# A change to a kernel

A Trainium2 kernel in Tile. Each change is traced through the code before it is run; then its result is given, and at the end why.

## The inputs

From the reference program:

~~~python
D_MODEL = 1024
BATCH = 1
SEQ = 512
DEPTH = 2
GRID_W = 64
CTX_LEN = 256
N_MIXERS = 2
N_CONV_LAYERS = (DEPTH + N_MIXERS - 1) // N_MIXERS
N_ATTN_LAYERS = DEPTH // N_MIXERS
HEAD_DIM = 128
N_HEADS = D_MODEL // HEAD_DIM
N_KV_HEADS = N_HEADS // 4
GQA_GROUP = N_HEADS // N_KV_HEADS
QKV_DIM = (N_HEADS + 2 * N_KV_HEADS) * HEAD_DIM
ROPE_THETA = 10000.0
ROPE_FREQS = HEAD_DIM // 4
Q_BLOCK = 128
D_FF = 2816
CONV_WIDTH = 3
N_SUBLAYERS = 3
N_MOD = 3
NORM_EPS = 1e-6
MACARON_WEIGHT = 0.5
kernel_name = "hybrid_conv_gqa_macaron_dit"
_drawn_inputs = setup_inputs
def setup_inputs(seed: int = 0) -> dict:
    key = jax.random.key(seed)
    ks = jax.random.split(key, 20)
    d, f = D_MODEL, D_FF
    nrm = jax.random.normal
    return {
        "x": nrm(ks[0], (BATCH, SEQ, d), jnp.float32),
        "c": nrm(ks[1], (BATCH, d), jnp.float32),
        "ctx": nrm(ks[2], (BATCH, CTX_LEN, d), jnp.float32),
        "c_ctx": nrm(ks[3], (d,), jnp.float32),
        "ada_w": nrm(ks[4], (DEPTH, d, N_SUBLAYERS * N_MOD * d), jnp.float32) * (0.5 * d ** -0.5),
        "ada_b": nrm(ks[5], (DEPTH, N_SUBLAYERS * N_MOD * d), jnp.float32) * 0.02,
        "norm_g": 1.0 + 0.02 * nrm(ks[6], (DEPTH, N_SUBLAYERS, d), jnp.float32),
        "final_g": 1.0 + 0.02 * nrm(ks[7], (d,), jnp.float32),
        "ffn_w_in": nrm(ks[8], (DEPTH, 2, d, 2 * f), jnp.float32) * d ** -0.5,
        "ffn_w_out": nrm(ks[9], (DEPTH, 2, f, d), jnp.float32) * f ** -0.5,
        "conv_w_in": nrm(ks[10], (N_CONV_LAYERS, d, 3 * d), jnp.float32) * d ** -0.5,
        "conv_w": nrm(ks[11], (N_CONV_LAYERS, CONV_WIDTH, d), jnp.float32) * CONV_WIDTH ** -0.5,
        "conv_w_out": nrm(ks[12], (N_CONV_LAYERS, d, d), jnp.float32) * d ** -0.5,
        "attn_w_qkv": nrm(ks[13], (N_ATTN_LAYERS, d, QKV_DIM), jnp.float32) * d ** -0.5,
        "attn_q_g": 1.0 + 0.02 * nrm(ks[14], (N_ATTN_LAYERS, HEAD_DIM), jnp.float32),
        "attn_k_g": 1.0 + 0.02 * nrm(ks[15], (N_ATTN_LAYERS, HEAD_DIM), jnp.float32),
        "attn_w_o": nrm(ks[16], (N_ATTN_LAYERS, N_HEADS * HEAD_DIM, d), jnp.float32) * (N_HEADS * HEAD_DIM) ** -0.5,
    }
def setup_inputs(seed=0):
    import zlib
    import numpy as np
    out = dict(_drawn_inputs(seed))
    spreads = {}
    factors = {'ctx': 5.278, 'norm_g': 4.064, 'final_g': 2.861, 'attn_q_g': 8.0, 'attn_k_g': 8.0}
    for name, (base, spread) in spreads.items():
        noise = np.random.default_rng([zlib.crc32(name.encode()), seed]).standard_normal(out[name].shape)
        drawn = base * np.exp(spread * noise) if base else spread * noise
        out[name] = __import__('jax').numpy.asarray(drawn.astype(out[name].dtype))
    for name, factor in factors.items():
        out[name] = (out[name] * factor).astype(out[name].dtype)
    return out
~~~

## The kernel

This version passes the check below.

~~~python
import numpy as np
from contextlib import ExitStack, contextmanager
import concourse.bass as bass
import concourse.tile as tile
from concourse import mybir
from concourse._compat import with_exitstack
from concourse.masks import make_identity
F32 = mybir.dt.float32
F32R = mybir.dt.float32r
BF16 = mybir.dt.bfloat16
AF = mybir.ActivationFunctionType
ALU = mybir.AluOpType
AX = mybir.AxisListType
PSUM = bass.MemoryType.PSUM
P = 128
D = 1024
KC = D // P
F = 2816
FC = F // P
NL = 512
NX = 256
NT = NL + NX
HEADS = 8
KVH = 2
HD = 128
EPS = 1e-6
GRID_W = 64
ROPE_THETA = 10000.0
NF = HD // 4
FFN_PARTS = (5, 5, 4, 4, 4)
CONV_PARTS = (4, 4)
ATTN_PARTS = (4, 4)
LAT, CTX = 0, 1
BOTH = ((LAT, 0, NL), (CTX, NL, NX))
HALVES = ((LAT, 0, NL // 2), (LAT, NL // 2, NL // 2))
ORDERED = {mybir.EngineType.PE, mybir.EngineType.SP}
BOOT_ORDERED = {mybir.EngineType.DVE, mybir.EngineType.Activation}
EARLY = ((0, 4), (0, 5))
VECTORS = (("cvec", 2 * KC), ("ada_b", 18 * KC), ("norm_g", 6 * KC), ("final_g", KC), ("conv_w", 3 * KC), ("attn_q_g", 2), ("attn_k_g", 2))
LN_EXP = "natural_log_exp_and_others"
@with_exitstack
def backbone(ctx: ExitStack, tc: tile.TileContext, a: dict, out: bass.AP):
    nc = tc.nc
    act, dve, pe = nc.scalar, nc.vector, nc.tensor
    const = ctx.enter_context(tc.tile_pool(name="const", bufs=1))
    xp = ctx.enter_context(tc.tile_pool(name="xp", bufs=1))
    tmp = ctx.enter_context(tc.tile_pool(name="tmp", bufs=4))
    wp = ctx.enter_context(tc.tile_pool(name="wp", bufs=3))
    def ctile(name, shape, dt=F32):
        return const.tile(shape, dt, name=name, tag=name)
    bank = {}
    @contextmanager
    def psum(**tags):
        with ExitStack() as st:
            for tag, n in tags.items():
                pool = st.enter_context(tc.tile_pool(name=f"ps{tag}", bufs=n, space=PSUM))
                for t in tag:
                    bank[t] = pool, tag
            yield
    def ptile(name, shape=(P, 512)):
        pool, tag = bank[name]
        return pool.tile(list(shape), F32, name=f"ps_{name}", tag=tag)
    packed = ctile("packed", [P, sum(n for _, n in VECTORS)])
    nc.sync.dma_start(packed, a["vectors"])
    vec, at = {}, 0
    for name, n in VECTORS:
        vec[name] = packed[:, at : at + n]
        at += n
    cvec = vec["cvec"].rearrange("p (k v) -> p k v", v=2)
    ada_b = vec["ada_b"].rearrange("p (i m k) -> p i m k", i=2, k=KC)
    norm_g = vec["norm_g"].rearrange("p (i s k) -> p i s k", i=2, k=KC)
    fin_g = vec["final_g"]
    conv_k = vec["conv_w"].rearrange("p (w k) -> p w k", k=KC)
    q_g, k_g = vec["attn_q_g"], vec["attn_k_g"]
    ones_r = ctile("ones_r", [P, P], F32R)
    dve.memset(ones_r.bitcast(F32), 1.0)
    pick = ctile("pick", [P, 2 * HEADS], F32R)
    dve.memset(pick.bitcast(F32), 0.0)
    dve.memset(pick[:, HEADS : HEADS + 1].bitcast(F32), 1.0)
    ones_f = ctile("ones_f", [P, 1])
    dve.memset(ones_f, 1.0)
    ones_b = ctile("ones_b", [P, 1], BF16)
    dve.memset(ones_b, 1.0)
    eps_t = {}
    for dim in (D, HD):
        eps_t[dim] = ctile(f"eps{dim}", [P, 1])
        dve.memset(eps_t[dim], EPS * dim / P)
    ident = ctile("ident", [P, P])
    make_identity(nc, ident)
    mods = [ctile(f"mods{i}", [P, 9, KC, 2]) for i in range(2)]
    scl = ctile("scl", [P, KC, 2])
    gat = ctile("gat", [P, KC, 2])
    stream = []
    def out_items(w, k0, npart):
        per = 4 if 4 * npart <= 2 * KC else 2
        for m0 in range(0, KC, per):
            stream.append((w[:, m0 : m0 + per, k0 : k0 + npart, :], per, npart))
    def w_list():
        for i in range(2):
            for s in range(3):
                if s == 1 and i == 0:
                    j0 = 0
                    for npart in CONV_PARTS:
                        for j in range(j0, j0 + npart):
                            stream.append((a["conv_w_in"][j][:, 0:2], 2, KC))
                            stream.append((a["conv_w_in"][j][:, 2:3], 1, KC))
                        out_items(a["conv_w_out"], j0, npart)
                        j0 += npart
                elif s == 1:
                    for t in range(6):
                        stream.append((a["attn_w_qkv"][t], 2, KC))
                    for h0 in (0, 4):
                        out_items(a["attn_w_o"], h0, 4)
                else:
                    b = 2 * i + (s // 2)
                    f0 = 0
                    for npart in FFN_PARTS:
                        for f in range(f0, f0 + npart):
                            stream.append((a["ffn_w_in"][b, f], 2, KC))
                        out_items(a["ffn_w_out"][b], f0, npart)
                        f0 += npart
    w_list()
    prepped = []
    def w_prep(n):
        src, nu, kc = stream[n]
        raw = wp.tile([P, 2 * D], F32, name=f"raw{n}", tag="raw", bufs=2)
        raw = raw[:, : nu * kc * P].rearrange("p (u k c) -> p u k c", u=nu, c=P)
        nc.sync.dma_start(raw, src)
        units, todo = [], []
        cuts = [slice(0, 4), slice(4, 8)] if n == 0 else [slice(0, kc)]
        per = KC // kc
        for u0 in range(0, nu, per):
            w = min(per, nu - u0)
            th, tl = (wp.tile([P, D], F32R, name=f"w{z}{n}_{u0}", tag="w" + z, bufs=6) for z in "hl")
            th, tl = (t[:, : w * kc * P].rearrange("p (u k c) -> p u k c", u=w, c=P) for t in (th, tl))
            units += [(th[:, u], tl[:, u]) for u in range(w)]
            todo += [(th[:, :, ks], tl[:, :, ks], raw[:, u0 : u0 + w, ks]) for ks in cuts]
        prepped.append(units)
        for t in todo[:: len(cuts)]:
            split(*t)
        return [t for n, t in enumerate(todo) if n % len(cuts)]
    nused = [0]
    def w_ahead(k):
        while len(prepped) < min(nused[0] + k, len(stream)):
            w_prep(len(prepped))
    def w_get(ahead=2):
        w_ahead(ahead)
        units = prepped[nused[0]]
        prepped[nused[0]] = None
        nused[0] += 1
        return units
    def split(dsth, dstl, src):
        act.activation(dsth, src, AF.Copy)
        dve.tensor_tensor(out=dstl, in0=src, in1=dsth.bitcast(F32), op=ALU.subtract)
    silu_c = ctile("silu_c", [P, KC, 2])
    ada_tasks = []
    ada_done = set()
    def ada_setup():
        act.activation(silu_c, cvec, AF.Sigmoid)
        dve.tensor_mul(silu_c, silu_c, cvec)
    def ada_put(i, hm, src_ps, vs):
        ks = slice(4 * (hm % 2), 4 * (hm % 2) + 4)
        for v in vs:
            dve.tensor_tensor(out=mods[i][:, hm // 2, ks, v], in0=src_ps[:, :, v], in1=ada_b[:, i, hm // 2, ks], op=ALU.add)
        ada_done.add((i, hm))
    boot_slots = [0]
    def ada_load(gp, i, hm):
        loaded = []
        for k in range(KC):
            n = boot_slots[0] % 10
            boot_slots[0] += 1
            w = gp.tile([P, 512], F32, name=f"adw{hm}_{k}", tag=f"g{'hl'[n % 2]}{n // 2}")
            nc.sync.dma_start(w, a["ada_w"][i, hm, :, k, :])
            loaded.append(w)
        return loaded
    def ada_direct(i, hm, loaded):
        ps = ptile("B")
        for k, w in enumerate(loaded):
            pe.matmul(ps[:2, :], silu_c[:, k, :], w, start=(k == 0), stop=(k == KC - 1))
            yield
        row = tmp.tile([P, NL], F32, name=f"adr{hm}", tag="t")
        act.activation(row[:2, :512], ps[:2, :], AF.Copy)
        pt = ptile("S", (P, 4, 2))
        for j in range(4):
            pe.transpose(pt[:, j, :], row[:2, j * P : (j + 1) * P], ident[:2, :2])
        ada_put(i, hm, pt, range(2))
    def ada_add(acc, w, k, v, first):
        if first:
            dve.tensor_scalar_mul(acc, w, silu_c[:, k, v : v + 1])
        else:
            dve.scalar_tensor_tensor(out=acc, in0=w, scalar=silu_c[:, k, v : v + 1], in1=acc, op0=ALU.mult, op1=ALU.add)
    def ada_split(i, hm, loaded):
        acc = apool.tile([P, 2, 512], F32, name=f"acc{i}_{hm}", tag="acc")
        for v in range(2):
            for k, w in enumerate(loaded):
                ada_add(acc[:, v, :], w, k, v, k == 0)
                yield
            pt = ptile("S", (P, 4, 2))
            for j in range(4):
                pe.matmul(pt[:, j, v : v + 1], acc[:, v, j * P : (j + 1) * P], ones_f, start=True, stop=True)
            ada_put(i, hm, pt, [v])
            yield
    def ada_task(i, hm, nv):
        st = {}
        def step(q):
            def run():
                if q == 0:
                    st["acc"] = apool.tile([P, 2, 512], F32, name=f"acc{i}_{hm}", tag="acc")
                acc = st["acc"]
                w = apool.tile([P, 2, 512], F32, name=f"aw{i}_{hm}_{q}", tag="aw", bufs=2)
                (nc.sync if (i, hm) in EARLY else nc.scalar).dma_start(w, a["ada_w"][i, hm, :, 2 * q : 2 * q + 2, :])
                for k in range(2):
                    for v in range(nv):
                        ada_add(acc[:, v, :], w[:, k, :], 2 * q + k, v, q == 0 and k == 0)
            return run
        def cut(v):
            acc = st["acc"][:, v, :]
            st["pieces"] = []
            for n in range(3):
                pc = apool.tile([P, 512], BF16, name=f"pc{i}_{hm}_{v}_{n}", tag=f"pc{n}")
                st["pieces"].append(pc)
                act.activation(pc, acc, AF.Copy)
                if n < 2:
                    dve.tensor_tensor(out=acc, in0=acc, in1=pc, op=ALU.subtract)
        def fin(v):
            if v == 0:
                st["pt"] = ptile("S", (P, 4, 2))
            for j in range(4):
                for n, pc in enumerate(st["pieces"]):
                    pe.matmul(st["pt"][:, j, v : v + 1], pc[:, j * P : (j + 1) * P], ones_b, start=(n == 0), stop=(n == 2))
        steps = [(False, step(q)) for q in range(3)]
        steps.append((False, lambda: (step(3)(), cut(0))))
        if nv == 1:
            steps.append((True, lambda: (fin(0), ada_put(i, hm, st["pt"], range(1)))))
        else:
            steps.append((True, lambda: (fin(0), cut(1))))
            steps.append((True, lambda: (fin(1), ada_put(i, hm, st["pt"], range(2)))))
        return steps
    def bg(n=1):
        for q in range(n):
            if ada_tasks and not (q and ada_tasks[0][0]):
                ada_tasks.pop(0)[1]()
    def mod_groups(i, m):
        return 1 if (i == 1 and m >= 5) else 2
    def ada_need(i, m):
        while not {(i, 2 * m), (i, 2 * m + 1)} <= ada_done:
            ada_tasks.pop(0)[1]()
    x_lat = xp.tile([P, KC, NL], F32, name="xl", tag="xl")
    xl = [x_lat[:, m, :] for m in range(KC)]
    ssq = xp.tile([P, NT], F32, name="ssq", tag="ssq")
    xc = [xp.tile([P, NX], F32, name=f"xc{m}", tag=f"xc{m}") for m in range(KC)]
    hh, hl = [None] * KC, [None] * KC
    def xs(m, off, n):
        return xl[m][:, off : off + n] if off < NL else xc[m]
    def sq_add(m, off, n):
        sl = ssq[:, off : off + n]
        if m == 0:
            act.activation(sl, xs(m, off, n), AF.Square)
        else:
            t = tmp.tile([P, NL], F32, name="sq", tag="t")
            act.activation(t[:, :n], xs(m, off, n), AF.Square)
            dve.tensor_add(sl, sl, t[:, :n])
    def preload_ln_exp():
        tc.keep_in_program_order(act.preload_act_table_set(LN_EXP))
    def rsqrt(r, ps, rows, n, dim):
        y = tmp.tile([P, NL], F32, name="y", tag="t")[:rows, :n]
        act.activation(y, ps, AF.Ln, scale=1.0 / dim)
        act.activation(y, y, AF.Exp, scale=-0.5)
        dve.tensor_mul(r, y, y)
        dve.scalar_tensor_tensor(out=r, in0=ps, scalar=-0.5 / dim, in1=r, op0=ALU.mult, op1=ALU.mult)
        dve.scalar_tensor_tensor(out=r, in0=r, scalar=1.5, in1=y, op0=ALU.add, op1=ALU.mult)
    def parts_of(src, n, dim):
        th = tmp.tile([P, NL], F32R, name="th", tag="th", bufs=1)[:, :n]
        tl = tmp.tile([P, NL], F32R, name="tl", tag="tl", bufs=1)[:, :n]
        act.activation(th, src, AF.Identity, bias=eps_t[dim])
        dve.scalar_tensor_tensor(out=tl, in0=src, scalar=eps_t[dim], in1=th.bitcast(F32), op0=ALU.add, op1=ALU.subtract)
        return th, tl
    def rstd_of(th, tl, n, dim, r):
        ps = ptile("S")[:, :n]
        pe.matmul(ps, ones_r, th, start=True, stop=False)
        pe.matmul(ps, ones_r, tl, start=False, stop=True)
        rsqrt(r, ps, P, n, dim)
    def scale_vec(i, s, ks=slice(0, KC)):
        for v in range(mod_groups(i, 3 * s + 1)):
            dve.scalar_tensor_tensor(out=scl[:, ks, v], in0=mods[i][:, 3 * s + 1, ks, v], scalar=1.0, in1=norm_g[:, i, s, ks], op0=ALU.add, op1=ALU.mult)
    def gate_vec(i, s, half):
        ada_need(i, 3 * s + 2)
        nv = mod_groups(i, 3 * s + 2)
        dve.tensor_scalar_mul(gat[:, :, :nv], mods[i][:, 3 * s + 2, :, :nv], 0.5 if half else 1.0)
    def norm_parts(grp):
        v, off, n = grp
        return parts_of(ssq[:, off : off + n], n, D)
    def norm_rstd(grp, th, tl):
        v, off, n = grp
        r = tmp.tile([P, NL], F32, name="r", tag="r", bufs=2)[:, :n]
        rstd_of(th, tl, n, D, r)
        return r
    def scaled(grp, r, m):
        v, off, n = grp
        t = tmp.tile([P, NL], F32, name="t", tag="t")[:, :n]
        dve.scalar_tensor_tensor(out=t, in0=xs(m, off, n), scalar=scl[:, m, v : v + 1], in1=r, op0=ALU.mult, op1=ALU.mult)
        return t
    def norm_mod(i, s, grp, r, ks=range(KC), ts={}):
        v, off, n = grp
        def low(m, t, hs):
            dve.scalar_tensor_tensor(out=hl[m][:, off : off + n], in0=t, scalar=mods[i][:, 3 * s, m, v : v + 1], in1=hs.bitcast(F32), op0=ALU.add, op1=ALU.subtract)
        late = None
        for m in ks:
            if off == 0:
                if m % 2 == 0:
                    pair = xp.tile([P, 2, NT], F32R, name=f"h{m // 2}", tag=f"h{m // 2}")
                    hh[m], hh[m + 1] = pair[:, 0, :], pair[:, 1, :]
                hl[m] = xp.tile([P, NT], F32R, name=f"hl{m}", tag=f"hl{m}")
            t = ts.get(m)
            if t is None:
                t = scaled(grp, r, m)
            hs = hh[m][:, off : off + n]
            act.activation(hs, t, AF.Identity, bias=mods[i][:, 3 * s, m, v : v + 1])
            if late:
                low(*late)
            late = m, t, hs
        low(*late)
    def mm3(ps, wh, wl, xh, xl, first, last):
        pe.matmul(ps, wh, xh, start=first, stop=False)
        pe.matmul(ps, wh, xl, start=False, stop=False)
        pe.matmul(ps, wl, xh, start=False, stop=last)
    def banks(grp, count, own=False):
        v, off, n = grp
        got = []
        tag = "A" if off == 0 else "B"
        if n == 512 or own:
            return [ptile(tag) for _ in range(count)]
        for c in range(0, count, 2):
            t = ptile(tag, (P, 2, 256))
            got += [t[:, 0, :], t[:, 1, :]][: count - c]
        return got
    def project(grp, units, ps, interleave=False, mid=None, hooks={}):
        v, off, n = grp
        up = list(zip(units, ps))
        order = interleave(up) if callable(interleave) else [(k, q) for k in range(KC) for q in up] if interleave else [(k, q) for q in up for k in range(KC)]
        for q, (k, ((wh, wl), p)) in enumerate(order):
            hook = hooks.get(q, mid if 2 * q == len(order) else None)
            if hook:
                hook()
            mm3(p[:, :n], wh[:, k, :], wl[:, k, :], hh[k][:, off : off + n], hl[k][:, off : off + n], k == 0, k == KC - 1)
    pending = []
    results = []
    gates = []
    def settle():
        if pending:
            pending.pop(0)()
    def out_steps(groups, gh, gl, npart, after):
        def run(grp, m0, units):
            v, off, n = grp
            ps = banks(grp, 2)
            for (wh, wl), p in zip(units, ps):
                for f in range(npart):
                    mm3(p[:, :n], wh[:, f, :], wl[:, f, :], gh[f][:, off : off + n], gl[f][:, off : off + n], f == 0, f == npart - 1)
            if gates:
                gates.pop()()
            for u, p in enumerate(ps):
                x = xs(m0 + u, off, n)
                dve.scalar_tensor_tensor(out=x, in0=p[:, :n], scalar=gat[:, m0 + u, v : v + 1], in1=x, op0=ALU.mult, op1=ALU.add)
        held = []
        m0 = 0
        while m0 < KC:
            units = w_get()
            for u0 in range(0, len(units), 2):
                run(groups[0], m0 + u0, units[u0 : u0 + 2])
                if after:
                    held.append((m0 + u0, units[u0 : u0 + 2]))
                    sq_add(m0 + u0, *groups[0][1:])
                    sq_add(m0 + u0 + 1, *groups[0][1:])
                yield
            if not after:
                for u0 in range(0, len(units), 2):
                    run(groups[1], m0 + u0, units[u0 : u0 + 2])
                    yield
            m0 += len(units)
            if after and m0 * 2 == KC:
                preload_ln_exp()
        if after:
            parts = norm_parts(groups[0])
            for m0, units in held[:2]:
                run(groups[1], m0, units)
            after(groups[0], parts)
            for m0, units in held[2:]:
                run(groups[1], m0, units)
                if after is final:
                    for m in range(m0 - 4 if m0 == 4 else m0, m0 + 2):
                        sq_add(m, *groups[1][1:])
            def squares():
                if after is not final:
                    for m in range(KC):
                        sq_add(m, *groups[1][1:])
                pending.append(lambda parts=norm_parts(groups[1]): after(groups[1], parts))
            pending.append(squares)
    def out_phase(*args):
        for _ in out_steps(*args):
            pass
    def gated(gp, count, name):
        return ([gp.tile([P, NT], F32R, name=f"{name}{z}{f}", tag=f"g{z}{f}") for f in range(count)] for z in "hl")
    def ffn(gp, i, s, groups, after, boot=None):
        gh, gl = gated(gp, max(FFN_PARTS), "g")
        def tail(grp, f, ps, pinned=False):
            v, off, n = grp
            t = tmp.tile([P, NL], F32, name="sg", tag="t")[:, :n]
            sig = act.activation(t, ps[0][:, :n], AF.Sigmoid)
            if pinned:
                tc.keep_in_program_order(sig)
            dve.tensor_mul(t, t, ps[0][:, :n])
            dve.tensor_mul(t, t, ps[1][:, :n])
            split(gh[f][:, off : off + n], gl[f][:, off : off + n], t)
        def first(lat, cxt):
            units = [w_get(1), w_get(1)]
            ps = [banks(lat, 2), banks(lat, 2)]
            halves = lambda up: [(k, q) for ks, us in ((0, (0, 2)), (0, (2, 4)), (4, (0, 4))) for k in range(ks, ks + 4) for q in up[slice(*us)]]
            project(lat, units[0] + units[1], ps[0] + ps[1], interleave=halves, hooks={q: boot for q in range(11)})
            units.append(w_get(1))
            boot()
            ps.append([ptile("B"), ptile("B")])
            project(lat, units[2], ps[2], hooks={4: boot, 10: boot})
            for c in (2, 0, 1):
                tail(lat, c, ps[c])
            boot()
            for c in range(3):
                ps = banks(cxt, 2)
                project(cxt, units[c], ps)
                bg()
                tail(cxt, c, ps)
        for pi, npart in enumerate(FFN_PARTS):
            f = 0
            if boot and pi == 0:
                first(*groups)
                f = 3
            while f < npart:
                cnt = 2 if (pi == 0 and f == 0) else 1
                units = [w_get() for _ in range(cnt)]
                rate = 2 if (i, s, pi) == (0, 0, 0) else 1
                for grp in groups:
                    if cnt == 2:
                        ps = [banks(grp, 2, own=True) for c in range(cnt)] if grp is groups[0] else []
                        for c in range(cnt):
                            if grp is not groups[0]:
                                ps.append(banks(grp, 2))
                            project(grp, units[c], ps[c], interleave=(c == 0 and grp is groups[0]), mid=settle if c else None)
                            if rate == 2:
                                bg()
                            if grp is groups[0]:
                                settle() if c == 0 else None
                            else:
                                tail(grp, f + c, ps[c])
                    else:
                        ps = [banks(grp, 2)]
                        project(grp, units[0][:1], ps[0][:1])
                        if grp is groups[0]:
                            bg(rate)
                        project(grp, units[0][1:], ps[0][1:])
                        bg(rate)
                        tail(grp, f, ps[0])
                    if cnt == 2 and grp is groups[0]:
                        for c in range(cnt):
                            tail(grp, f + c, ps[c], pinned=True)
                f += cnt
            if pi == 0:
                gates.append(lambda: gate_vec(i, s, True))
            out_phase(groups, gh, gl, npart, after if pi == len(FFN_PARTS) - 1 else None)
    def conv(gp, i, s, groups, after):
        gh, gl = gated(gp, max(CONV_PARTS), "z")
        def head(grp, ps):
            v, off, n = grp
            u = gp.tile([P, NL + 2], F32, name="u", tag="u", bufs=2)
            dve.memset(u[:, 0:1], 0.0)
            dve.memset(u[:, n + 1 : n + 2], 0.0)
            t = tmp.tile([P, NL], F32, name="cv", tag="t")[:, :n]
            act.activation(t, ps[0][:, :n], AF.Copy)
            dve.tensor_mul(u[:, 1 : n + 1], t, ps[1][:, :n])
            return u
        def tail(grp, j, jj, u, p):
            v, off, n = grp
            y = tmp.tile([P, NL], F32, name="cy", tag="t")[:, :n]
            dve.tensor_scalar_mul(y, u[:, 0:n], conv_k[:, 0, j : j + 1])
            dve.scalar_tensor_tensor(out=y, in0=u[:, 1 : n + 1], scalar=conv_k[:, 1, j : j + 1], in1=y, op0=ALU.mult, op1=ALU.add)
            dve.scalar_tensor_tensor(out=y, in0=u[:, 2 : n + 2], scalar=conv_k[:, 2, j : j + 1], in1=y, op0=ALU.mult, op1=ALU.add)
            dve.tensor_mul(y, y, p[:, :n])
            split(gh[jj][:, off : off + n], gl[jj][:, off : off + n], y)
        j = 0
        for pi, npart in enumerate(CONV_PARTS):
            for jj in range(npart):
                first = pi == 0 and jj == 0
                cv = w_get()
                bb = w_get()
                us = {}
                for grp in groups:
                    ps = banks(grp, 2, own=first)
                    project(grp, cv, ps, interleave=first)
                    settle()
                    us[grp] = head(grp, ps)
                    bg(2)
                    ps = banks(grp, 1)
                    project(grp, bb, ps, mid=settle)
                    tail(grp, j, jj, us[grp], ps[0])
                j += 1
            if pi == 0:
                gates.append(lambda: gate_vec(i, s, False))
            out_phase(groups, gh, gl, npart, after if pi == 1 else None)
    def attention(gp, i, s, after):
        isq = HD ** -0.5
        kh, kl = ([gp.tile([P, NT], F32R, name=f"k{z}{g}", tag=f"k{z}{g}") for g in range(KVH)] for z in "hl")
        vh, vl = ([gp.tile([P, 6, HD], F32R, name=f"v{z}{g}", tag=f"v{z}{g}") for g in range(KVH)] for z in "hl")
        qf = [gp.tile([P, NL], F32, name=f"qf{h}", tag=f"qf{h}") for h in range(HEADS)]
        rq = gp.tile([P, 4, HEADS], F32, name="rq", tag="rq")
        nrq = gp.tile([P, 4, HEADS], F32, name="nrq", tag="nrq")
        with tc.tile_pool(name="rope", bufs=1) as rp, psum(A=4, B=2, S=1, Q=1):
            rope_c = rp.tile([P, NL], F32, name="rope_c", tag="rope_c")
            rope_s = rp.tile([P, NL], F32, name="rope_s", tag="rope_s")
            pq = ptile("Q", (HEADS, NL))
            def turned(dst, p, g, n):
                w = tmp.tile([P, NL], F32, name="hw", tag="t")[:, :n]
                for b in range(4):
                    act.activation(w[32 * b : 32 * b + 32], p[32 * (b ^ 1) : 32 * (b ^ 1) + 32], AF.Copy)
                dve.scalar_tensor_tensor(out=dst, in0=p, scalar=g[:, 0:1], in1=rope_c, op0=ALU.mult, op1=ALU.mult)
                dve.scalar_tensor_tensor(out=w, in0=w, scalar=g[:, 1:2], in1=rope_s, op0=ALU.mult, op1=ALU.mult)
                dve.tensor_add(dst, dst, w)
            def k_head(p, u, grp):
                v, off, n = grp
                t = tmp.tile([P, NL], F32, name="hs", tag="t")[:, :n]
                act.activation(t, p, AF.Square)
                parts = parts_of(t, n, HD)
                q = tmp.tile([P, NL], F32, name="hq", tag="r", bufs=2)[:, :n]
                if v == LAT:
                    turned(q, p, k_g, n)
                else:
                    dve.tensor_scalar_mul(q, p, k_g[:, 0:1])
                def post():
                    r = tmp.tile([P, NL], F32, name="hr", tag="t")[:, :n]
                    rstd_of(*parts, n, HD, r)
                    dve.tensor_mul(q, q, r)
                    split(kh[u][:, off : off + n], kl[u][:, off : off + n], q)
                return post
            def q_head(p, h):
                t = tmp.tile([P, NL], F32, name="hs", tag="t")
                act.activation(t, p, AF.Square)
                th, tl = parts_of(t, NL, HD)
                turned(qf[h], p, q_g, NL)
                def post():
                    pe.matmul(pq, pick[:, HEADS - h : 2 * HEADS - h], th, start=(h == 0), stop=False)
                    pe.matmul(pq, pick[:, HEADS - h : 2 * HEADS - h], tl, start=False, stop=(h == HEADS - 1))
                return post
            lat, cxt = BOTH
            heads = []
            def behind(n):
                work = {}
                def step(j):
                    if j:
                        work["post"]()
                    if j < n:
                        work["post"] = heads.pop(0)()
                if n:
                    step(0)
                return {3 * j + 2 * (n == 1): lambda j=j: step(j) for j in range(1, n + 1)}
            def q_project(h, n, tag="A"):
                p = ptile(tag)
                project(lat, wq[h % 2 : h % 2 + 1], [p], hooks=behind(n))
                heads.append(lambda: q_head(p, h))
            def k_project(grp, n):
                ps = banks(grp, 2, own=(grp is lat))
                project(grp, wk, ps, interleave=(grp is lat), hooks=behind(n))
                heads.extend(lambda u=u: k_head(ps[u][:, : grp[2]], u, grp) for u in range(KVH))
            wk, wq = w_get(), w_get()
            nc.sync.dma_start(rope_c, a["rope_c"])
            nc.sync.dma_start(rope_s, a["rope_s"])
            k_project(lat, 0)
            settle()
            q_project(0, 0)
            settle()
            q_project(1, 0)
            wq = w_get(1)
            q_project(2, 0, "B")
            k_project(cxt, 1)
            w_ahead(1)
            for h in range(3, HEADS):
                if h % 2 == 0:
                    wq = w_get()
                q_project(h, 2 if 4 <= h < 7 else 1)
            wv = w_get()
            w_ahead(1)
            for sc in range(6):
                post = heads.pop(0)() if heads else None
                p = ptile("B", (P, 2, 256))[:, 0, :]
                ts = slice(sc * P, (sc + 1) * P)
                for k in range(KC):
                    if post and k == KC // 2:
                        post()
                    wvh, wvl = (t[:, 2 * (k % 4) : 2 * (k % 4) + 2, :] for t in wv[k // 4])
                    pe.matmul(p, hh[k][:, ts], wvh, start=(k == 0), stop=False)
                    pe.matmul(p, hl[k][:, ts], wvh, start=False, stop=False)
                    pe.matmul(p, hh[k][:, ts], wvl, start=False, stop=(k == KC - 1))
                for g in range(KVH):
                    pg = p[:, g * HD : (g + 1) * HD]
                    act.activation(vh[g][:, sc, :], pg, AF.Copy)
                    dve.tensor_tensor(out=vl[g][:, sc, :], in0=pg, in1=vh[g][:, sc, :].bitcast(F32), op=ALU.subtract)
                if sc == 3:
                    r8 = tmp.tile([P, NL], F32, name="r8", tag="r", bufs=2)[:HEADS, :]
                    rsqrt(r8, pq, HEADS, NL, HD)
            pt = ptile("S", (P, 4, HEADS))
            for b in range(4):
                pe.transpose(pt[:, b, :], r8[:, b * P : (b + 1) * P], ident[:HEADS, :HEADS])
            dve.tensor_scalar_mul(rq, pt, isq)
            dve.tensor_scalar_mul(nrq, pt, -isq)
        def o_tiles(g):
            if g == 0:
                ts = [xp.tile([P, NT], F32R, name=f"oa{f}", tag=f"hl{f}") for f in range(8)]
            else:
                ts = [gp.tile([P, NL], F32R, name=f"ob{f}", tag=f"qf{f}") for f in range(4)]
                ts += [gp.tile([P, NT], F32R, name=f"oc{t}", tag=t) for t in ("kh0", "kl0", "vh0", "vl0")]
            return [t[:, :NL] for t in ts[:4]], [t[:, :NL] for t in ts[4:]]
        with tc.tile_pool(name="core", bufs=2) as cp, psum(C=2, O=1), ExitStack() as more:
            more.enter_context(psum(T=3))
            gates.append(lambda: gate_vec(i, s, False))
            st = {}
            def scores(h, blk):
                g = h // 4
                if blk == 0:
                    qh = tmp.tile([P, NL], F32R, name="qh", tag="r", bufs=2)
                    ql = tmp.tile([P, NL], F32R, name="ql", tag=("th", "tl")[h % 2], bufs=1)
                    split(qh, ql, qf[h])
                    st[h] = qh, ql
                qh, ql = st[h]
                qs = slice(blk * P, (blk + 1) * P)
                sc = ptile("C", (P, 1024))[:, :NT]
                for off, n in ((0, NL), (NL, NX)):
                    p = sc[:, off : off + n]
                    pe.matmul(p, qh[:, qs], kh[g][:, off : off + n], start=True, stop=False)
                    pe.matmul(p, qh[:, qs], kl[g][:, off : off + n], start=False, stop=False)
                    pe.matmul(p, ql[:, qs], kh[g][:, off : off + n], start=False, stop=True)
                sm = tmp.tile([P, 4], F32, name="sm", tag="st", bufs=4)
                dve.reduce_max(sm[:, 0:1], sc, axis=AX.X)
                dve.tensor_mul(sm[:, 1:2], sm[:, 0:1], nrq[:, blk, h : h + 1])
                pr = cp.tile([P, NT], F32, name="pr", tag="pr")
                act.activation(pr, sc, AF.Exp, bias=sm[:, 1:2], scale=rq[:, blk, h : h + 1], accum_out=sm[:, 2:3])
                dve.reciprocal(sm[:, 3:4], sm[:, 2:3])
                if blk % 2:
                    act.activation(pr, pr, AF.Copy, scale=sm[:, 3:4])
                else:
                    dve.tensor_scalar_mul(pr, pr, sm[:, 3:4])
                return pr
            def turn(h, blk, pr):
                half, qq = divmod(blk, 2)
                if qq == 0:
                    st["p"] = [xp.tile([P, 6, 2 * P], F32R, name=f"p{z}", tag=f"h{2 * half + z}") for z in range(2)]
                ph, pl = st["p"]
                for c0 in (0, 3):
                    pt = ptile("T", (P, 4, P))[:, :3, :]
                    for c in range(3):
                        pe.transpose(pt[:, c, :], pr[:, (c0 + c) * P : (c0 + c + 1) * P], ident)
                    at = slice(c0, c0 + 3), slice(qq * P, (qq + 1) * P)
                    split(ph[:, *at], pl[:, *at], pt)
                return ph, pl
            def values(h, half, ph, pl):
                g = h // 4
                if half == 0:
                    st["po"] = ptile("O", (P, 2, 2 * P))
                    if h % 4 == 0:
                        st["o"] = o_tiles(g)
                p = st["po"][:, half, :]
                for c in range(6):
                    mm3(p, vh[g][:, c, :], vl[g][:, c, :], ph[:, c, :], pl[:, c, :], c == 0, c == 5)
                hs = slice(half * 2 * P, (half + 1) * 2 * P)
                oh, ol = st["o"]
                split(oh[h % 4][:, hs], ol[h % 4][:, hs], p)
            blocks = [(h, blk) for h in range(HEADS) for blk in range(4)]
            ready = [scores(*blocks[0]), scores(*blocks[1])]
            late = None
            filler = iter(())
            for n, (h, blk) in enumerate(blocks):
                if n + 2 < len(blocks):
                    ready.append(scores(*blocks[n + 2]))
                p = turn(h, blk, ready[n])
                ready[n] = None
                if late:
                    values(*late)
                    if late[:2] == (3, 1):
                        more.close()
                        more.enter_context(psum(T=2, AB=1))
                        filler = out_steps(HALVES, *st["o"], 4, None)
                    late = None
                elif n > 16:
                    next(filler, None)
                if blk % 2:
                    late = (h, blk // 2, *p)
            values(*late)
            for _ in filler:
                pass
            oh, ol = st["o"]
        with psum(A=4, B=3, S=1):
            out_phase(HALVES, oh, ol, 4, after)
    def final(grp, parts):
        v, off, n = grp
        r = norm_rstd(grp, *parts)
        def scaled():
            for m in range(KC):
                x = xs(m, off, n)
                dve.scalar_tensor_tensor(out=x, in0=x, scalar=fin_g[:, m : m + 1], in1=r, op0=ALU.mult, op1=ALU.mult)
                if m % 2:
                    pair = out[m - 1 : m + 1, :, off : off + n].rearrange("m p n -> p m n")
                    nc.sync.dma_start(pair, x_lat[:, m - 1 : m + 1, off : off + n])
        results.append(scaled)
    for i in range(2):
        for hm in range(18):
            if i or hm > 3:
                ada_tasks.extend(ada_task(i, hm, mod_groups(i, hm // 2)))
    def then(i, s):
        def go(grp, parts):
            if grp[1] == 0:
                ada_need(i, 3 * s)
                ada_need(i, 3 * s + 1)
                scale_vec(i, s)
            norm_mod(i, s, grp, norm_rstd(grp, *parts))
        return go
    with tc.tile_pool(name="apool", bufs=1) as apool, tc.tile_pool(name="g0", bufs=1) as gp, psum(A=4, B=3, S=1):
        lat, cxt = BOTH
        boot_order = ctx.enter_context(ExitStack())
        boot_order.enter_context(tc.manual_schedule(engines=BOOT_ORDERED))
        ada_setup()
        scale = ada_direct(0, 2, ada_load(gp, 0, 2))
        for _ in range(KC):
            next(scale)
        for m in range(KC):
            nc.sync.dma_start(xl[m], a["x"][m, :, :NL])
        preload_ln_exp()
        shift = ada_direct(0, 0, ada_load(gp, 0, 0))
        for _ in range(3):
            next(shift)
        for m in range(KC):
            sq_add(m, 0, NL)
        parts = norm_parts(lat)
        r = norm_rstd(lat, *parts)
        for _ in range(3):
            next(shift)
        next(scale, None)
        for _ in range(2):
            next(shift)
        scale_vec(0, 0, slice(0, 4))
        ts = {m: scaled(lat, r, m) for m in range(2)}
        next(shift, None)
        rest = w_prep(0)
        norm_mod(0, 0, lat, r, range(2), ts)
        for t in rest:
            split(*t)
        norm_mod(0, 0, lat, r, range(2, 4))
        def boot_steps():
            scale = ada_direct(0, 3, ada_load(gp, 0, 3))
            shift = ada_load(gp, 0, 1)
            for m in range(KC):
                nc.sync.dma_start(xc[m], a["x"][m, :, NL:])
            for _ in range(KC):
                next(scale)
                yield
            shift = ada_split(0, 1, shift)
            for _ in range(KC):
                next(shift)
            next(scale, None)
            scale_vec(0, 0, slice(4, 8))
            for _ in range(2):
                yield
            next(shift)
            norm_mod(0, 0, lat, r, range(4, 8))
            yield
            for m in range(KC):
                sq_add(m, NL, NX)
                next(shift)
            parts = norm_parts(cxt)
            yield
            rx = norm_rstd(cxt, *parts)
            yield
            next(shift)
            norm_mod(0, 0, cxt, rx)
            yield
            boot_order.close()
        steps = boot_steps()
        boot = lambda: next(steps, None)
        ffn(gp, 0, 0, BOTH, then(0, 1), boot)
        conv(gp, 0, 1, BOTH, then(0, 2))
        ffn(gp, 0, 2, BOTH, then(1, 0))
        ffn(gp, 1, 0, BOTH, then(1, 1))
        bg(len(ada_tasks))
    with tc.tile_pool(name="g1", bufs=1) as gp:
        attention(gp, 1, 1, then(1, 2))
    with tc.tile_pool(name="g2", bufs=1) as gp, psum(A=4, B=3, S=1):
        ffn(gp, 1, 2, HALVES, final)
        settle()
        settle()
        for scaled in results:
            scaled()
def _rope_tables():
    t = np.arange(NL)
    row = (t // GRID_W).astype(np.float32)
    col = (t % GRID_W).astype(np.float32)
    inv = (np.float32(ROPE_THETA) ** (-np.arange(NF, dtype=np.float32) / np.float32(NF))).astype(np.float32)
    c = np.empty((P, NL), np.float32)
    s = np.empty((P, NL), np.float32)
    for ax, pos in enumerate((row, col)):
        ang = inv[:, None] * pos[None, :]
        for half in range(2):
            sl = slice(64 * ax + 32 * half, 64 * ax + 32 * half + 32)
            c[sl] = np.cos(ang)
            s[sl] = np.sin(ang) if half else -np.sin(ang)
    return c, s
def _layout(i):
    def arr(name):
        return np.asarray(i[name])
    def vec(v):
        return v.reshape(*v.shape[:-1], KC, P)
    o = {}
    xt = np.concatenate([arr("x")[0], arr("ctx")[0]], axis=0).T
    o["x"] = xt.reshape(KC, P, NT)
    o["cvec"] = np.stack([vec(arr("c")[0]).T, vec(arr("c_ctx")).T], axis=-1)
    o["ada_w"] = arr("ada_w").reshape(2, KC, P, 18, 512).transpose(0, 3, 2, 1, 4)
    o["ada_b"] = arr("ada_b").reshape(2, 9, KC, P).transpose(3, 0, 1, 2)
    o["norm_g"] = vec(arr("norm_g")).transpose(3, 0, 1, 2)
    o["final_g"] = vec(arr("final_g")).T
    o["ffn_w_in"] = arr("ffn_w_in").reshape(4, KC, P, 2, FC, P).transpose(0, 4, 2, 3, 1, 5)
    o["ffn_w_out"] = arr("ffn_w_out").reshape(4, FC, P, KC, P).transpose(0, 2, 3, 1, 4)
    w = arr("conv_w_in")[0].reshape(KC, P, 3, KC, P).transpose(3, 1, 2, 0, 4)
    o["conv_w_in"] = w[:, :, [1, 2, 0]]
    o["conv_w"] = vec(arr("conv_w")[0]).transpose(2, 0, 1)
    o["conv_w_out"] = arr("conv_w_out")[0].reshape(KC, P, KC, P).transpose(1, 2, 0, 3)
    w = arr("attn_w_qkv")[0].reshape(KC, P, 6, 2, P)
    qk = w.transpose(2, 1, 3, 0, 4)
    v = w[:, :, 5].transpose(1, 0, 2, 3).reshape(1, P, 2, KC, P)
    o["attn_w_qkv"] = np.concatenate([qk[4:5], qk[0:4], v], axis=0)
    for n in ("attn_q_g", "attn_k_g"):
        g = arr(n)[0].reshape(2, 2, NF)
        o[n] = np.stack([g.reshape(P), g[:, ::-1].reshape(P)], axis=1)
    o["attn_w_o"] = arr("attn_w_o")[0].reshape(KC, P, KC, P).transpose(1, 2, 0, 3)
    o["rope_c"], o["rope_s"] = _rope_tables()
    o["vectors"] = np.concatenate([o.pop(n).reshape(P, -1) for n, _ in VECTORS], axis=1)
    return {k: np.ascontiguousarray(v, dtype=np.float32) for k, v in o.items()}
def kernel(**inputs):
    import concourse.bacc as _bacc
    import concourse.tile as _tile
    from concourse.bass_utils import run_bass_kernel_spmd as _run
    nc = _bacc.Bacc("TRN2", target_bir_lowering=False, num_devices=1)
    arrays, args = {}, {}
    for name, v in _layout(inputs).items():
        arrays[f"in_{name}"] = v
        args[name] = nc.dram_tensor(f"in_{name}", v.shape, F32, kind="ExternalInput").ap()
    out = nc.dram_tensor("out_0", (KC, P, NL), F32, kind="ExternalOutput").ap()
    with _tile.TileContext(nc) as tc, tc.manual_schedule(engines=ORDERED):
        backbone(tc, args, out)
    r = _run(nc, [arrays], core_ids=[0])
    got = r.results[0]["out_0"]
    return np.ascontiguousarray(got.reshape(D, NL).T)[None]
~~~

## The check

Each version is built for the chip and then run in the instruction-level simulator with its race detector on. The run must end, and the outputs must be finite and agree with the reference within bounds. A version can fail by a data race, a semaphore race, a deadlock, NaN or inf, wrong values, a read of memory that it has not written, or a refusal by the build. The simulator fills memory that was never written with NaN and refuses most reads of bytes that still belong to an earlier tile. Tile gives a tile its slot at its first write; tiles of one tag take their slots in the order in which the code first writes them, while other ready work may be reordered; a deadlock over slots is found when the kernel is built.

## Change 1, to the kernel above

~~~diff
--- before.py
+++ after.py
@@ -33,7 +33,7 @@
 LAT, CTX = 0, 1
 BOTH = ((LAT, 0, NL), (CTX, NL, NX))
 HALVES = ((LAT, 0, NL // 2), (LAT, NL // 2, NL // 2))
-ORDERED = {mybir.EngineType.PE, mybir.EngineType.SP}
+ORDERED = {mybir.EngineType.PE, mybir.EngineType.SP, mybir.EngineType.Activation}
 BOOT_ORDERED = {mybir.EngineType.DVE, mybir.EngineType.Activation}
 EARLY = ((0, 4), (0, 5))
 VECTORS = (("cvec", 2 * KC), ("ada_b", 18 * KC), ("norm_g", 6 * KC), ("final_g", KC), ("conv_w", 3 * KC), ("attn_q_g", 2), ("attn_k_g", 2))
@@ -350,10 +350,12 @@
         if pending:
             pending.pop(0)()
     def out_steps(groups, gh, gl, npart, after):
-        def run(grp, m0, units):
+        def run(grp, m0, units, between=None):
             v, off, n = grp
             ps = banks(grp, 2)
-            for (wh, wl), p in zip(units, ps):
+            for u, ((wh, wl), p) in enumerate(zip(units, ps)):
+                if between and u:
+                    between()
                 for f in range(npart):
                     mm3(p[:, :n], wh[:, f, :], wl[:, f, :], gh[f][:, off : off + n], gl[f][:, off : off + n], f == 0, f == npart - 1)
             if gates:
@@ -381,9 +383,8 @@
                 preload_ln_exp()
         if after:
             parts = norm_parts(groups[0])
-            for m0, units in held[:2]:
-                run(groups[1], m0, units)
-            after(groups[0], parts)
+            run(groups[1], *held[0])
+            run(groups[1], *held[1], lambda: after(groups[0], parts))
             for m0, units in held[2:]:
                 run(groups[1], m0, units)
                 if after is final:
@@ -434,20 +435,20 @@
                 first(*groups)
                 f = 3
             while f < npart:
-                cnt = 2 if (pi == 0 and f == 0) else 1
+                cnt = (3 if groups is HALVES else 2) if (pi == 0 and f == 0) else 1
                 units = [w_get() for _ in range(cnt)]
                 rate = 2 if (i, s, pi) == (0, 0, 0) else 1
                 for grp in groups:
-                    if cnt == 2:
-                        ps = [banks(grp, 2, own=True) for c in range(cnt)] if grp is groups[0] else []
+                    if cnt > 1:
+                        ps = [banks(grp, 2, own=(c < 4 - cnt)) for c in range(cnt)] if grp is groups[0] else []
                         for c in range(cnt):
                             if grp is not groups[0]:
                                 ps.append(banks(grp, 2))
-                            project(grp, units[c], ps[c], interleave=(c == 0 and grp is groups[0]), mid=settle if c else None)
+                            project(grp, units[c], ps[c], interleave=(c == 0 and grp is groups[0]), mid=settle if cnt == 2 and c else None)
                             if rate == 2:
                                 bg()
                             if grp is groups[0]:
-                                settle() if c == 0 else None
+                                settle() if c < cnt - 1 else None
                             else:
                                 tail(grp, f + c, ps[c])
                     else:
@@ -458,7 +459,7 @@
                         project(grp, units[0][1:], ps[0][1:])
                         bg(rate)
                         tail(grp, f, ps[0])
-                    if cnt == 2 and grp is groups[0]:
+                    if cnt > 1 and grp is groups[0]:
                         for c in range(cnt):
                             tail(grp, f + c, ps[c], pinned=True)
                 f += cnt
~~~

### Trace

1. The hunks in order.
 - `ORDERED` gains `mybir.EngineType.Activation`, so the whole kernel is built with PE, SP and Activation held to program order.
 - `run` in `out_steps` gains `between`, called before the second unit's matmuls. It touches PE order around one "B" tile.
 - `after(groups[0], parts)` moves from behind `held[1]` to the middle of `held[1]`. It touches bank S, tags h0-h3, hl0-hl7, t and r.
 - In `ffn`, `cnt` becomes 3 for `HALVES`, with three `w_get()` calls, `own=(c < 4 - cnt)`, `settle()` for c < cnt - 1, and three pinned tails. It touches tags wh, wl, raw and the A and B banks.

2. The `between` hunk, PSUM. For `groups[1]` (off 512 or 256, n = 256), `banks` gives one tile `ptile("B", (P, 2, 256))`, and the units take [:, 0, :] and [:, 1, :] of the same bank. Does a matmul in between break a group? Unit 0 ends with `f == npart - 1` as stop before `between()` runs, and the inserted matmuls of `rstd_of` go to `ptile("S")`, another bank. Unit 1's start then clears the bank's written bits but leaves unit 0's data, as the Trainium skill's PSUM page says (bits, not bytes). Unit 0 never accumulates again. The vector read of both halves comes after unit 1 and belongs to the same tile, so it is ordered behind it. No fault here.

3. The moved `after`: who still reads the tiles it rewrites? `norm_mod` with off == 0 allocates new `h{m // 2}` and `hl{m}` tiles. In an out phase the matmuls read `gh` and `gl`, not `hh` or `hl`. At the end of attention `oh, ol` are the g = 1 tiles (qf0-qf3, kh0, kl0, vh0, vl0), because `o_tiles(0)` alone uses the hl tags, and its readers are drained by `for _ in filler`. `ada_need` may run queued tasks there, but the hunk leaves their order relative to `bg` calls as it was, since `out_steps` holds no `bg`. For `final`, `after` only computes `r` and appends to `results`. The moved call closes.

4. The `cnt` hunk for cnt == 2. `own=(c < 2)` is true for c = 0 and 1, as before; `c < cnt - 1` is c == 0; `mid=settle if cnt == 2 and c` is the old value. The non-`HALVES` feed-forwards keep their issue order.

5. The `cnt` hunk for `HALVES`, PSUM. In `ffn(gp, 1, 2, HALVES, final)` with pi = 0, f = 0, `groups[0]` is (LAT, 0, 256), so the tag is A. c = 0: own true, two A tiles. c = 1: own false, one A tile of two halves. c = 2: one more. That makes four, and `psum(A=4, B=3, S=1)` gives four. For `groups[1]` each c takes one B tile and its tail follows at once. c = 0 is interleaved only where each unit has its own bank, so two open groups never share a bank. This fits.

6. The same hunk, weight slots. `units = [w_get() for _ in range(cnt)]` runs before any `project`. `w_get(ahead=2)` calls `w_ahead(2)`, which preps while `len(prepped) < nused[0] + 2`. Call the first five `ffn_w_in[3, f]` items W0 to W4.
 - The last `w_get` of the attention output phase already prepped W0.
 - Get 0: nused at W0, preps W1.
 - Get 1: nused at W1, preps W2.
 - Get 2: nused at W2, preps W3.
 Each item is `(…, 2, KC)`: kc = 8, `per` = 1, so u0 = 0 and 1, and two `wh` and two `wl` tiles each. The tags have `bufs=6`. W0, W1 and W2 fill 2 + 2 + 2 = 6 slots; W3 asks for a seventh and an eighth. Under cnt = 2 the second get stopped at W2, six tiles exactly. `first` also holds three items, but by `w_get(1)`, which preps none beyond.

7. When do W0's slots come back? Its tiles are read by `project(grp, units[0], …)` for both groups. So the last reader is the PE matmul run of `groups[1]`, c = 0, written in the code after all of `groups[0]`. W3's first write is `act.activation(dsth, src, AF.Copy)` in `split`, written in the code before any of these projections. The question is whether ACT work needed by that last reader comes later on ACT.

8. Follow the second half's inputs. At the end of the attention output phase `out_steps` does `pending.append(squares)` for `groups[1]` = (LAT, 256, 256). `squares` runs in the first `settle()`, after `project` of c = 0 for `groups[0]`; it emits `act.activation(..., AF.Square)` and the `norm_parts` Identity. The second `settle()`, after c = 1, runs `after(groups[1], parts)`, hence `rsqrt` with `AF.Ln` and `AF.Exp`, then `norm_mod`, whose `act.activation(hs, t, AF.Identity, …)` writes `hh[m][:, 256:512]`. All of these stand behind W3's split in ACT's program order. `project(groups[1], units[0], …)` reads exactly `hh[k][:, 256:512]`.

9. Close the loop with the first hunk. With ACT in `ORDERED`:
 - W3's Copy on ACT needs a `wh` slot of W0.
 - That slot needs the `groups[1]` c = 0 matmuls on PE.
 - Those matmuls need `hh` columns 256 to 511, written by ACT's Identity from `norm_mod`.
 - ACT may not issue that Identity before W3's Copy.
 That is a cycle. Could something else free a slot? W1 and W2 are also read by `groups[1]` later, and W0's tiles are the oldest two. PE is ordered too, so it cannot reach those matmuls by another way, and their operands would be missing anyhow. Before ACT joined `ORDERED`, the later squares and norm work could pass the waiting Copy, which is why ordering makes the difference. `tc.keep_in_program_order(sig)` adds nothing to this.

10. Could ordering alone stop the build earlier? In the conv, `cv` and `bb` plus the next `cv` take 2 + 1 + 2 = 5 of six `wh` slots. In the attention `wk, wq` and one more prepped item make 6, and later gets use `w_get(1)` where three are live. The boot already ran with ACT ordered under `BOOT_ORDERED`. An earlier cycle there would have the same kind of result; none is established.

11. No new operand or memory type appears: matmuls, scalings and copies keep their engines, and the three tails use `gh[0..2]` of five. `gated` tiles were allocated before the loop.

12. Weighing. The moved `after` and the PSUM counts hold. The fault is the combination of three unshortened `w_get()` calls, four items against six weight slots, with ACT forced into program order: W3's split waits on matmuls that wait on ACT work behind it. It does not depend on timing, and no wrong data can come before it, because slot cycles are found at build. The forecast is a deadlock.

Verdict before the run: it deadlocks (chance of passing: 4 in 100).

### Result

The version deadlocked.

~~~text
DeadlockException: Deadlock detected!
Tile wh141_0_19747 (needed by I-19751, InstActivation from kernel.py::153) is waiting for a slot of tag 'wh' of pool 'wp' (bufs=6); all of that tag's slots are held by wh138_0_19458, wh138_1_19460, wh139_0_19727, wh139_1_19729, wh140_0_19737, wh140_1_19739.
Tile raw143_20274 (needed by I-20275, InstDMACopy from kernel.py::128) is waiting for a slot of tag 'raw' of pool 'wp' (bufs=2); all of that tag's slots are held by raw141_19745, raw142_20154.
If the tiles on a line above must be live at the same time, raise bufs= for their tag or give some of them another tag.
  line 851, in kernel: with _tile.TileContext(nc) as tc, tc.manual_schedule(engines=ORDERED):
~~~

## Trying a fix

Steps 6 to 9 found this fault. In the message, wh138, wh139 and wh140 are W0 to W2 with two tiles each, filling bufs=6, and wh141_0 is W3. The repair must keep the third w_get() from prepping W3 before the projections.

~~~diff
--- before.py
+++ after.py
@@ -437,5 +437,5 @@
             while f < npart:
                 cnt = (3 if groups is HALVES else 2) if (pi == 0 and f == 0) else 1
-                units = [w_get() for _ in range(cnt)]
+                units = [w_get(2 if c < 2 else 1) for c in range(cnt)]
                 rate = 2 if (i, s, pi) == (0, 0, 0) else 1
                 for grp in groups:
~~~

The third get now finds W2 prepped and adds nothing, so six wh tiles are live. W3 and W4 are prepped at f = 3, after every reader of W0 to W2 in the code, so the wait points backward. Counts of one and two keep their gets. A later fault could have been hidden, but the last out phase holds four wh tiles plus at most two, r needs two slots, and A needs four banks. These counts fit. Chance of passing: 90 in 100.

The patched version passed the check.

The run confirms that the patch cures the fault for the check, in the simulator and not on a chip, and that no second fault was hidden behind it. Activation's order, the moved `after` and the opening of three items all stay. What it gives up is prepping W3 ahead of the opening's projections; its load and split now come at f = 3. The repair did not have to be made at the third `w_get()`: anything that breaks the cycle would do, such as enough slots of `wh` and `wl`, if they fit. No run tested a hunk of the change alone.

## Why change 1 failed

The rule comes from the code (`ORDERED`, bufs=6) and the message: on an engine held to program order, a tile's first write must not wait for a slot whose last reader needs work issued later on that engine. In the kernel above, `cnt` 2 stopped the prep at W2, six tiles exactly, and Activation was outside `ORDERED` as well. The `raw143` line likely follows from the stuck split.

On a chip. The build stops while the instructions are being ordered, so no program exists and nothing reaches a chip.

The trace in hindsight. The forecast was right. Steps 6 to 9 decided it. What step 9 says of an ACT outside `ORDERED` rests on the code: no run shown here tried it with three items. The patched version builds with Activation still in `ORDERED`, which settles step 10's doubt about an earlier cycle.

To carry over. Where a change forces an engine into program order or raises the number of tiles of a tag that are live at once, count the tiles of the tag against its `bufs`, prefetch included, and check whether the last reader that frees a slot needs work issued later on the engine that waits for that slot.
